# A change to a kernel

A Trainium2 kernel in raw Bass. Each change is traced through the code before it is run; then its result is given, and at the end why.

## The inputs

From the reference program:

~~~python
D_MODEL = 1024
BATCH = 1
SEQ = 256
DEPTH = 2
DEC_BATCH = 8
DEC_SEQ = 1
PAST_LEN = 256
PAGE_SIZE = 128
D_POOL = D_MODEL // 2
POOL_WINDOWS = (2, 4, 8, 16)
POOL_GROUP = D_POOL // len(POOL_WINDOWS)
POOL_HIST = max(POOL_WINDOWS) - 1
D_CONV = D_MODEL // 2
CONV_WIDTH = 3
HEAD_DIM = 64
N_HEADS = D_MODEL // HEAD_DIM
N_KV = 4
GROUP = N_HEADS // N_KV
D_ATTN = N_HEADS * HEAD_DIM
D_KV = N_KV * HEAD_DIM
ROT_DIM = HEAD_DIM // 4
ROPE_THETA = 500000.0
CMP_LEN = 32
CMP_STRIDE = 16
SEL_LEN = 64
N_SEL = 8
WINDOW = 512
Q_BLOCK = 64
FORCE_SCORE = 1.0e4
LN_EPS = 1e-5
ALPHA = (2 * DEPTH) ** 0.25
BETA = (8 * DEPTH) ** -0.25
IN_SIZES = (D_POOL, D_POOL,
            D_CONV, D_CONV, D_CONV, D_CONV,
            D_ATTN, D_KV, D_KV, D_KV, D_KV, D_KV, D_KV, 3 * N_HEADS, D_ATTN,
            3 * D_MODEL)
D_IN = sum(IN_SIZES)
kernel_name = 'nsa_pool_conv_gated_hybrid_step'
~~~

The reference program's inputs, by name, type and shape:

~~~text
x_prompt: float32 [1, 256, 1024]
x_sample: float32 [8, 1, 1024]
cache_k_cmp: float32 [2, 20, 128, 4, 64]
cache_v_cmp: float32 [2, 20, 128, 4, 64]
cache_k_sel: float32 [2, 20, 128, 4, 64]
cache_v_sel: float32 [2, 20, 128, 4, 64]
page_table: int32 [8, 2]
state_k_win: float32 [2, 8, 256, 4, 64]
state_v_win: float32 [2, 8, 256, 4, 64]
state_pool: float32 [2, 8, 15, 512]
state_conv: float32 [2, 8, 2, 512]
w_in: float32 [2, 1024, 9776]
pool_w: float32 [2, 4, 128, 128]
pool_scale: float32 [2, 512]
conv_w: float32 [2, 3, 512]
cmp_pe: float32 [2, 2, 32, 64]
cmp_w: float32 [2, 2, 2048, 64]
proj_a: float32 [2, 512, 1024]
proj_b: float32 [2, 512, 1024]
proj_c: float32 [2, 1024, 1024]
w_out: float32 [2, 1024, 1024]
ln_g: float32 [2, 1024]
ln_b: float32 [2, 1024]
~~~

## The kernel

This version passes the check below. Parts that the changes do not touch are left out, as marked.

~~~python
from contextlib import ExitStack
import numpy as np
import concourse.bass as bass
from concourse import mybir
F32 = mybir.dt.float32
F32R = mybir.dt.float32r
BF16 = mybir.dt.bfloat16
I32 = mybir.dt.int32
ALU = mybir.AluOpType
ACT = mybir.ActivationFunctionType
AX_X = mybir.AxisListType.X
P = 128
DEPTH = 2
D_MODEL = 1024
SEQ = 256
NB = 8
T = SEQ + NB
PAST = 256
KEYS = PAST + 1
HD = 64
HEADS = 16
PAIRS = HEADS // 2
GP = 2
R = 4
CT = 16
TAPS = 32
CMP_CACHED = NB * 2 * 4 * P // 2
CMP_OWN = 2 * 4 * SEQ // 2
NC = 15
KT8 = D_MODEL // P
ALPHA = (2 * DEPTH) ** 0.25
EPS = 1e-5
QK = HD ** -0.5
MASKED = -1.0e30
FLOOR = -1.0e29
WINDOWS = (2, 4, 8, 16)
HIST = 15
KC, VC, KS, KW, VS, VW, Q, NG = 0, 2, 4, 6, 8, 10, 12, 20
PU, CB, CC, CX, PZ, CZ, AZ = 21, 25, 29, 33, 37, 41, 45
KEPT = 53
LATE = 38
Y_A_HI, Y_B_HI, Y_C_HI, M_HI = VS, CZ, KC, AZ
LATE_PV = 46
ROPED = [KS, KS + 1, KW, KW + 1] + list(range(Q, Q + 8))
ROPE_PAIRS = [KS, KW] + list(range(Q, Q + 8, 2))
RING = 5
K_HI, Q_HI = 2, 6
WARM = 11
PRM = {}
# ... lines 50 to 54 left out
N_PRM = _at
CST = {}
# ... lines 57 to 63 left out
N_CST = _at
ST_PP, ST_PS, ST_CP, ST_CS, N_ST = 0, 60, 540, 548, 612
FIRST_TILES = [*range(KC, VS), *range(Q, NG + 1), *range(VS, Q), *range(NG + 1, 25)]
COMPRESS_STEPS = (
    {16: [("cmp_k", 0)], 18: [("cmp_sum", 0), ("cmp_v", 0)], 19: [("cmp_rope", 0)], 21: [("cmp_sum", 1)]},
    {13: [("cmp_k", 0)], 14: [("cmp_v", 0)], 16: [("cmp_sum", 0)], 18: [("cmp_sum", 1)], 19: [("cmp_rope", 0)]})
AFTER_PLACE = {
# ... lines 71 to 74 left out
AFTER_OUT = {1: [("shift", 0)], 3: [("square", 0), ("square", 1)], 4: [("square", 2), ("square", 3)],
             5: [("square", 4)], 6: [("square", 5)]}
def make_order(l):
    order = []
# ... lines 79 to 84 left out
    for p in range(PAIRS):
# ... lines 86 to 88 left out
        for g2 in range(2):
# ... lines 90 to 109 left out
            if u in POOL_AFTER:
                order.append(("pool", POOL_AFTER.index(u)))
    order += [("turn", HEADS - 2), ("one_cmp_scores", 0), ("one_scores", 0), ("dense", 41), ("turn", HEADS - 1),
              ("dense", 42), ("pv", PAIRS - 1), ("pv_out", PAIRS - 1), ("one_turn", 0), ("conv", 0), ("dense", 43), ("one_pv", 0), ("conv", 1),
              ("dense", 44), ("conv", 2), ("dense", 45), ("one_scores", 1), ("dense", 46), ("one_turn", 1),
# ... lines 115 to 117 left out
              ("dense", 52), ("y_high", 1), ("y_rest", 0), ("y_high", 2)]
    for n in range(3 * GATE_RING):
        order.append(("gate", n))
        order += [[("y_rest", 1), ("y_rest", 2), ("y", 3)], [("y_high", 3)], [("y_rest", 3), ("y", 4)],
                  [("y_high", 4)], [("y_rest", 4), ("y", 5)], [("y_high", 5)], [("y_rest", 5)], [], []][n]
    for i in range(KT8):
        if i >= GATE_RING:
            order += [("gate", 3 * i + j) for j in range(3)]
        order.append(("merge", i))
    for i in range(KT8):
        order += [("out", i)] + AFTER_OUT.get(i, [])
    if l == DEPTH - 1:
        return order + [("mean", 0), ("square", 6), ("square", 7), ("norm", 0)]
    order += [("pre_k", 0), ("pre_k", 1), ("pre_k", 2), ("mean", 0), ("pre_k", 3), ("square", 6), ("square", 7)]
    order += [("pre_k", t) for t in range(4, KT8)] + [("pre_v", t) for t in range(KT8)]
    return order + [("norm", 0)]
POOL_AFTER = (2, 3, 4, 6, 7, 9, 10, 12)
CMP_PV_AFTER = (3, 5)
GATE_RING = 3
COPIES = 4
SHIFT_AT = 2
Y_PARTS = [(CB, Y_B_HI, 4), (PU, Y_A_HI, 4)] + [(Q + 2 * n, Y_C_HI + 2 * n, 2) for n in range(4)]
ORDERS = [make_order(l) for l in range(DEPTH)]
STEPS = [(l, step, i) for l in range(DEPTH) for step, i in ORDERS[l]]
_silu = [s for s in ORDERS[0] if s[0] == "silu" or s[0] == "dense" and s[1] >= AZ]
SIGMOIDS, SIGMOIDS_BEFORE = len(_silu), {s: n + 1 for n, s in enumerate(_silu)}
SLOTS_OF_STEP = {"dense": 1, "cmp_k": 1, "cmp_v": 1, "gate": 1, "merge": 2, "out": 1, "pre_k": 1, "pre_v": 1}
COMPRESS = ("cmp_k", "cmp_v", "pre_k", "pre_v")
SLOT_OF, SLOTS, SPLIT_SLOTS = {}, 0, []
for _l, _step, _i in STEPS:
    if _step in SLOTS_OF_STEP and not (_step in ("pre_k", "pre_v") and _i):
        SLOT_OF[_l, _step, _i] = SLOTS
        if _step not in COMPRESS:
            SPLIT_SLOTS += range(SLOTS, SLOTS + SLOTS_OF_STEP[_step])
        SLOTS += SLOTS_OF_STEP[_step]
SPLIT_NO = {n: d for d, n in enumerate(SPLIT_SLOTS)}
SPLITS = len(SPLIT_SLOTS)
HI_RING = 3
D0, D1, SA, SB, PT0, PT1, OT, MI = range(8)
def banks_of(l, step, i):
    if step in ("pre_k", "pre_v"):
        return [] if i else [(PT0, PT1)[step == "pre_v"]]
    if l and step in ("cmp_k", "cmp_v"):
# ... lines 161 to 165 left out
    if step == "merge":
        return [SA, SB, PT0] if i % 2 == 0 else [PT1, OT, MI]
    if step == "out":
        return [(KEPT + 3 * KT8 + i) % 2]
    if step in ("turn", "cmp_pv"):
        return [PT0, PT1]
    if step == "scores":
        return [SA, SB, MI]
    if step == "pv":
        return [OT]
    if step == "mix":
        return [(SA, SB, PT0, PT1)[i]]
    if step == "v_rows":
        return [(PT0, PT1)[i]]
    if step == "one_scores":
        return [(SA, PT0)[i]]
    if step == "one_turn":
        return [(PT1, SB)[i]]
    if step == "one_pv":
        return [OT] if i else []
    return {"v_new": [OT], "cmp_k": [SA, SB], "gates": [MI],
            "cmp_v": [OT, PT0], "cmp_rope": [MI],
            "cmp_vrows": [SB], "cmp_scores": [SA], "cmp_back": [PT1], "cmp_turn": [PT0], "one_cmp_scores": [SB],
            "one_cmp_turn": [MI], "one_out": [MI]}.get(step, [])
def plan_fills():
    fill, total = {}, [0] * 8
    for l, step, i in STEPS:
        for j, b in enumerate(banks_of(l, step, i)):
            total[b] += 1
            fill[l, step, i, j] = (b, total[b])
    return fill
FILL = plan_fills()
BY_SLOT = set(SLOTS_OF_STEP)
def filled_count(l, step, i, j):
    bank, k = FILL[l, step, i, j]
    return bank, sum(1 for (_, s, _, _), (b, m) in FILL.items() if b == bank and m <= k and s not in BY_SLOT)
def plan_splits():
    split = {}
    for l, step, i in STEPS:
        if (l, step, i) in SLOT_OF and step not in COMPRESS:
            used = [SPLIT_NO[SLOT_OF[l, step, i] + j] for j in range(SLOTS_OF_STEP[step])]
            split[l, step, i] = [d + 2 for d in used if d + 2 < SPLITS]
    for l in range(DEPTH):
        for p in range(PAIRS):
            split[l, "scores", p] = split.pop((l, "dense", 25 + 2 * p))
        for n, tile in enumerate(FIRST_TILES):
            for step, i in COMPRESS_STEPS[l].get(n, []):
                if step in ("cmp_k", "cmp_v"):
                    split[l, step, i] = split.pop((l, "dense", FIRST_TILES[n + 1]))
        split[l, "norm", 0] = split[l, "out", KT8 - 1]
        split[l, "out", KT8 - 1], split[l, "out", KT8 - 2] = split[l, "out", KT8 - 2], []
    return split
SPLIT_AT = plan_splits()
SWAP_AFTER = {SLOT_OF[l, "dense", n + 1] + 1: (l, n) for l in range(DEPTH) for n in [KC, VC] + ROPE_PAIRS}
PARAMS_AT = {SLOT_OF[l, "dense", RING]: l for l in range(DEPTH)}
CROSS_AFTER = {SLOT_OF[l, step, 0] + l: (l, n) for l in range(DEPTH) for n, step in enumerate(("cmp_k", "cmp_v"))}
ROPE_Z = [0, 2, 0, 2, 4, 6]
VECTOR_STEPS = 100
def trunk(nc, x_in, weights, params, consts, pages, kcmp, vcmp, ksel, vsel, kwin, vwin,
          y_out, kv_out, state_out, kwin_out, vwin_out):
    n_pool = kcmp.shape[1]
    with ExitStack() as ctx:
        def sb(name, shape, dt=F32):
            return ctx.enter_context(nc.sbuf_tensor(name, shape, dt))
        def sem(name):
            return ctx.enter_context(nc.semaphore(name))
        bank = [ctx.enter_context(nc.psum_tensor(f"bank{b}", [P, 512], F32)) for b in range(8)]
        def shared(name, shape, at, dt=F32R):
            return nc.alloc_sbuf_tensor_at(name, shape, dt, offset=at)
        x_hi = sb("x_hi", [P, KT8, T], F32R)
# ... lines 236 to 245 left out
        ring_at = nc.sbuf_base
        ring = sb("ring", [P, RING, KT8, P])
        w_lo = shared("w_lo", [P, RING, KT8, P], ring_at)
        w_hi = sb("w_hi", [P, HI_RING, KT8, P], F32R)
        cache_a = sb("cache_a", [P, 10 * GP * PAST])
        cache_b = sb("cache_b", [P, 10 * GP * PAST])
        prm = sb("prm", [P, N_PRM])
        cst = sb("cst", [P, N_CST])
        page = sb("page", [1, NB * 2], I32)
        causal_b = sb("causal_b", [P, P], BF16)
        ident_b = sb("ident_b", [P, P], BF16)
        ones = sb("ones", [P, P])
        eps = sb("eps", [P, 1])
        v_rows = sb("v_rows", [P, 2, 4 * P])
        v_new_c = sb("v_new_c", [P, GP, 2, NB])
        v_new = sb("v_new", [2 * NB, GP * P])
        gate = sb("gate", [P, 99])
        gate_d = sb("gate_d", [P, NB, HEADS])
        kc_all = sb("kc_all", [P, GP, NB + 1, CT])
        vc_all = sb("vc_all", [P, GP, NB + 1, CT])
        vc_rep = sb("vc_rep", [P, GP, 8, CT])
        kc_bd = sb("kc_bd", [P, GP, 2, CT])
        vc_one = sb("vc_one", [P, GP, P])
        bias = sb("bias", [P, 2])
        tmp = sb("tmp", [P, 3, 288])
# ... lines 271 to 288 left out
        rstd = sb("rstd", [P, T])
        z_shift, z_sum, mean_sq = tmp[:, 0, 0:T], tmp[:, 1, 0:T], tmp[:, 2, 0:T]
        NE = HIST + SEQ
# ... lines 292 to 321 left out
        def c(name):
            at, n = CST[name]
            return cst[:, at:at + n]
        def pr(name, i=0, n=None):
            at, size = PRM[name]
            return prm[:, at + i:at + i + (size if n is None else n)]
        ident, perm = c("ident"), c("perm")
# ... lines 329 to 339 left out
        output_ready, last_ready, centered = sem("output_ready"), sem("last_ready"), sem("centered")
        scaled, residual = sem("scaled"), sem("residual")
# ... lines 342 to 362 left out
        k_new_ready = sem("k_new_ready")
        one_max_ready, one_exped, one_probs = sem("one_max_ready"), sem("one_exped"), sem("one_probs")
        sel_v_used = sem("sel_v_used")
        sigmoids = sem("sigmoids")
        pooled, convolved = sem("pooled"), sem("convolved")
        y_ready = sem("y_ready")
        y_hi_ready, y_split = sem("y_hi_ready"), sem("y_split")
        m_hi_ready, m_split = sem("m_hi_ready"), sem("m_split")
        merged, squared, std_ready = sem("merged"), sem("squared"), sem("std_ready")
        mean_ready, squared_sum = sem("mean_ready"), sem("squared_sum")
        shift_sum, shift_ready, shifted = sem("shift_sum"), sem("shift_ready"), sem("shifted")
        z_summed, squares_summed = sem("z_summed"), sem("squares_summed")
        mean_squared, var_ready = sem("mean_squared"), sem("var_ready")
        state_ready, state_staged = sem("state_ready"), sem("state_staged")
        pool_goes = sem("pool_goes")
        k_stored, v_stored, state_stored, win_copied, y_stored = (
            sem("k_stored"), sem("v_stored"), sem("state_stored"), sem("win_copied"), sem("y_stored"))
        block = ctx.enter_context(nc.Block())
        def wait_slot(eng, l, step, i, j=None):
            s = SLOT_OF[l, step, i] + (SLOTS_OF_STEP[step] - 1 if j is None else j)
            eng.wait_ge(slots_done, RING + s + 1)
        def wait_filled(eng, l, step, i, j=0):
            b, k = filled_count(l, step, i, j)
            eng.wait_ge(filled[b], k)
        def wait_emptied(eng, l, step, i, j=0):
            b, k = FILL[l, step, i, j]
            eng.wait_ge(emptied[b], k)
        @block.sync
        def _(sp):
            def load(row, i):
                return sp.dma_start(ring[:, i % RING, :, :], weights[row].rearrange("a p (k n) -> (a p) k n", k=KT8)
                                    ).then_inc(landed[i % RING], 16)
            def swap(l, first):
                for n in (first, first + 1):
                    wait_emptied(sp, l, "dense", n)
                if first in ROPE_PAIRS:
                    u = ROPE_PAIRS.index(first)
                    if u == 0:
                        sp.wait_ge(z_clear, 1)
                    if 2 <= u < 4:
                        sp.wait_ge(roped, l * len(ROPED) + 2 * (u - 1))
                    if u >= 4:
                        sp.wait_ge(cmp_swapped, 2 * l + u - 3)
                    dst = ROPE_Z[u]
                    for at in (0, 8, HD, HD + 8):
# ... lines 408 to 410 left out
                else:
                    if first == KC:
                        sp.wait_ge(z_clear, 1)
                    dst = 4 if first == KC else 6
                    for at in (0, HD):
                        sp.dma_start(z[HD - at:2 * HD - at, dst:dst + 2, 0:SEQ], h[at:at + HD, first:first + 2, 0:SEQ]
                                     ).then_inc(own_landed[first // VC], 16)
            def cross(l, which):
                for j in range(1 if l else 2):
                    wait_emptied(sp, l, ("cmp_k", "cmp_v")[which], 0, j)
                if l:
                    wait_emptied(sp, l - 1, ("pre_k", "pre_v")[which], 0)
                for at in (0, HD):
                    sp.dma_start(other[HD - at:2 * HD - at, which], halves[at:at + HD, which]
                                 ).then_inc(other_landed[which], 16)
            load(slice(0, 1), 0)
            for k in range(KT8 // 2):
                part = slice(2 * k, 2 * k + 2)
                sp.dma_start(m[:, part, :], x_in[:, part, :]).then_inc(x_loaded[k], 16)
            load(slice(1, 2), 1)
            for n in range(2, SLOTS):
                before = n - RING
                if before >= 0:
                    sp.wait_ge(slots_done, RING + before + 1)
                load(slice(n, n + 1), n)
                if before in SWAP_AFTER:
                    swap(*SWAP_AFTER[before])
                if before in CROSS_AFTER:
                    cross(*CROSS_AFTER[before])
                if n in PARAMS_AT:
                    l = PARAMS_AT[n]
                    sp.wait_ge(x_ready, (l + 1) * (KT8 // 2))
                    sp.dma_start(prm[:, :], params[l]).then_inc(params_loaded, 16)
            for k in range(KT8 // 2):
                part = slice(2 * k, 2 * k + 2)
                if k < KT8 // 2 - 1:
                    sp.wait_ge(output_ready, k + 1)
                else:
                    sp.wait_ge(last_ready, 1)
                sp.dma_start(y_out[:, part, :], m[:, part, :]).then_inc(y_stored, 16)
            sp.wait_ge(y_stored, KT8 // 2 * 16)
        @block.gpsimd
        def _(pool):
            pool.dma_start(page[:, :], pages).then_inc(pages_loaded, 16)
            pool.memset(ones[:, :], 1.0 / D_MODEL).then_inc(ones_ready, 1)
            pool.memset(eps[:, :], EPS)
            pool.memset(zf, 0.0).then_inc(z_clear, 1)
            for which in range(2):
                pool.memset(own_rows[which][:, :, 1, :], 0.0)
            for t in (kc_all, vc_all, kc_bd):
                dims = " ".join("abcd"[:len(t.shape) - 1])
                pool.memset(t[tuple(slice(None) for _ in t.shape)].rearrange(f"p {dims} -> p ({dims})"), 0.0)
            pool.memset(p_cmp[:, :], 0.0)
            pool.wait_ge(landed[RING - 1], 16)
            pool.dma_start(cst[:, :], consts).then_inc(consts_loaded, 16)
            pool.wait_ge(consts_loaded, 16)
            pool.tensor_copy(causal_b[:, :], c("causal"))
            pool.tensor_copy(ident_b[:, :], ident).then_inc(tables_ready, 1)
            pool.wait_ge(pages_loaded, 16)
            def load_pages(l, cache, dst_of, landed_sem):
                with pool.Fori(0, NB) as b:
                    for half in range(2):
                        pg = pool.value_load(page[0:1, bass.ds(b * 2 + half, 1)], min_val=0, max_val=n_pool - 1)
                        pool.dma_start(dst_of(b, half), cache[bass.ds(l, 1), bass.ds(pg, 1)].rearrange(
                            "a b p n -> (a b p) n" if len(cache.shape) == 4 else "a b p g n -> (a b p) g n")
                            ).then_inc(landed_sem, 16)
            def cmp_dst(view):
                return lambda b, half: view[:, bass.ds(b * 2 + half, 1), :].rearrange("p s t -> p (s t)")
            def go():
                pool.sem_inc(pool_goes, 1)
            for l in range(DEPTH):
                if l == 0:
                    pool.wait_ge(x_ready, KT8 // 2)
                    go()
                    load_pages(l, kcmp, cmp_dst(cmp_view[0]), cmp_k_landed)
                    load_pages(l, vcmp, cmp_dst(cmp_view[1]), cmp_v_landed)
# ... lines 487 to 490 left out
                pool.wait_ge(max_ready, l * HEADS + 2)
                wait_slot(pool, l, "cmp_k", 0)
                go()
                load_pages(l, ksel, lambda b, half: k_one[:, bass.ds(b, 1), :, half * P:half * P + P].rearrange(
# ... lines 495 to 549 left out
                if l + 1 < DEPTH:
                    wait_filled(pool, l, "one_scores", 1)
                    wait_emptied(pool, l, "merge", 0)
                    go()
                    load_pages(l + 1, kcmp, cmp_dst(cmp_view[0]), cmp_k_landed)
                    wait_filled(pool, l, "one_pv", 1)
                    go()
                    load_pages(l + 1, vcmp, cmp_dst(cmp_view[1]), cmp_v_landed)
                for i in range(1, KT8 - 1):
                    if i == 1:
                        pool.wait_ge(shifted, l + 1)
                    else:
                        wait_emptied(pool, l, "out", i)
                    go()
                    pool.tensor_tensor(z_sum, z_sum if i > 1 else z[:, 0, :], z[:, i, :], ALU.add).then_inc(z_summed, 1)
                    pool.wait_ge(squared, l * KT8 + i + 1)
                    go()
                    pool.tensor_tensor(h[:, 0, :], h[:, 0, :], h[:, i, :], ALU.add).then_inc(squares_summed, 1)
                    pool.wait_ge(z_summed, l * (KT8 - 2) + i)
                    pool.wait_ge(squares_summed, l * (KT8 - 2) + i)
            pool.wait_ge(win_copied, 2 * COPIES * DEPTH * 16)
            pool.wait_ge(k_stored, DEPTH * 16)
            pool.wait_ge(v_stored, DEPTH * 16)
            pool.wait_ge(state_stored, DEPTH * 16)
        @block.tensor
        def _(pe):
            pe.sem_inc(slots_done, RING)
            def keep_warm(times, columns):
                for n in range(times):
                    pe.matmul(bank[OT][:, 0:columns], ones[:, :], c("rope_c")[:, 0:columns] if columns > P else ones[:, :],
                              start=True, stop=True)
            pe.wait_ge(ones_ready, 1)
            keep_warm(WARM, P)
            for l in range(DEPTH):
                def weight(i):
                    s = i % RING
                    pe.wait_ge(landed[s], (i // RING + 1) * 16)
                    return ring[:, s]
                def split_weight_at(i):
                    d = SPLIT_NO[i]
                    pe.wait_ge(w_lo_ready, d + 1)
                    return w_hi[:, d % HI_RING], w_lo[:, i % RING]
                def out_bank(step, i, j=0):
                    b, k = FILL[l, step, i, j]
                    if k > 1:
                        pe.wait_ge(emptied[b], k - 1)
                    return bank[b]
                def done(ins, step, i, j=0):
                    b, _ = FILL[l, step, i, j]
                    ins.then_inc(filled[b], 1)
                def product(out, w, rhs, k0=0, kn=KT8, ready=None):
                    w_high, w_rest = w
                    for k in range(kn):
                        if ready:
                            ready(k)
                        high, rest = rhs(k)
                        pe.matmul(out, w_high[:, k0 + k, :], high, start=(k == 0), stop=False)
                        pe.matmul(out, w_rest[:, k0 + k, :], high, start=False, stop=False)
                        ins = pe.matmul(out, w_high[:, k0 + k, :], rest, start=False, stop=(k == kn - 1))
                    return ins
                def own_scores(out, n, keys):
                    for q in range(2):
                        for gp in range(GP):
                            for b4 in range(4):
                                b = 4 * q + b4
                                ins = pe.matmul(out[32 * b4:32 * b4 + 32, 0:n], q_pad[:, b, gp, :], keys(b, gp),
                                                start=(q == 0 and gp == 0), stop=(q == 1 and gp == 1),
                                                skip_group_check=True)
                    return ins
                def cached_tap(out, w, which, tap):
                    return pe.matmul(out[:, 0:CMP_CACHED // KT8].rearrange("p (n m) -> p n m", m=32), w[:, tap, :],
                                     tap_view[which][:, tap], start=(tap == 0), stop=(tap == KT8 - 1))
                def x_tile(k):
                    return x_hi[:, k, :], x_lo[:, k, :]
                for step, i in ORDERS[l]:
# ... lines 625 to 749 left out
                        def factors(rows, part):
                            q_high, k_high = z_r[rows, Q_HI + i % 2, :], z_r[rows, K_HI:K_HI + 4, :]
                            q_rest, k_rest = h_r[rows, tile, :], h_r[rows, KS:KS + 4, :]
                            return ((q_high, k_high), (q_rest, k_high), (q_high, k_rest))[part]
                        def late_scores(g2, br, part):
                            q_of, k_of = factors(slice(g2 * HD, g2 * HD + HD), part)
                            pe.matmul(late[g2][:, br * 2 * P:(br + 1) * 2 * P], q_of[:, P:2 * P],
                                      k_of[:, 2 * br + gp, 0:2 * P], start=(br == 0 and part == 0), stop=False,
                                      skip_group_check=True)
                        def early_scores(g2, part):
                            q_of, k_of = factors(slice(g2 * HD, g2 * HD + HD), part)
                            return pe.matmul(early[:, g2 * 2 * P:(g2 + 1) * 2 * P].rearrange("p (a n) -> p a n", a=2),
                                             q_of[:, 0:P], k_of[:, gp:gp + 3:2, 0:P],
                                             start=(g2 == 1 and part == 0), stop=False, skip_group_check=True)
                        def masked(bank_, parts, j):
                            done(pe.matmul(parts, ident_b[:, :],
                                           causal_b[:, :].unsqueeze(1).to_broadcast([P, parts.shape[1], P]),
                                           start=False, stop=True, skip_group_check=True), step, i, j)
# ... lines 768 to 904 left out
                    elif step == "out":
                        def merge_tile(k):
                            return h_r[:, M_HI + k, :], m_lo[:, k, :]
                        def shift_at(k):
                            if k == SHIFT_AT:
                                wait_emptied(pe, l, "out", 0)
                                pe.matmul(bank[SA][:, 0:T], ones[:, :], z[:, 0, :], start=True, stop=True
                                          ).then_inc(shift_sum, 1)
# ... lines 913 to 916 left out
                        elif i == 0:
                            outs = [out_bank(step, n)[:, 0:T] for n in range(2)]
                            ws = []
                            for ks in (range(0, KT8 - 1), range(KT8 - 1, KT8)):
                                for n in range(2):
                                    if n == len(ws):
                                        ws.append(split_weight_at(SLOT_OF[l, step, n]))
                                    for k in ks:
# ... lines 925 to 927 left out
                                        w_high, w_rest = ws[n]
                                        pe.matmul(outs[n], w_high[:, k, :], high, start=(k == 0), stop=False)
                                        pe.matmul(outs[n], w_rest[:, k, :], high, start=False, stop=False)
                                        ins = pe.matmul(outs[n], w_high[:, k, :], rest, start=False,
                                                        stop=(k == KT8 - 1))
                                    if k == KT8 - 1:
                                        ins.then_inc(slots_done, 1)
                    elif step == "square":
                        if i == KT8 - 2:
                            pe.wait_ge(squares_summed, (l + 1) * (KT8 - 2))
                            pe.matmul(bank[SB][:, 0:T], ones[:, :], h[:, 0, :], start=True, stop=False)
                        elif i == KT8 - 1:
                            pe.wait_ge(squared, (l + 1) * KT8)
                            pe.matmul(bank[SB][:, 0:T], ones[:, :], h[:, i, :], start=False, stop=True
                                      ).then_inc(squared_sum, 1)
                    elif step == "mean":
                        pe.wait_ge(shift_ready, l + 1)
                        pe.wait_ge(z_summed, l * (KT8 - 2) + KT8 - 2)
                        pe.matmul(bank[SA][:, 0:T], ones[:, :], z_sum, start=True, stop=False)
                        wait_emptied(pe, l, "out", KT8 - 1)
                        pe.matmul(bank[SA][:, 0:T], ones[:, :], z[:, KT8 - 1, :], start=False, stop=True
                                  ).then_inc(mean_ready, 1)
        @block.scalar
        def _(act):
            def round_weight(slot, d):
                act.activation(w_hi[:, d % HI_RING], ring[:, slot % RING], ACT.Copy).then_inc(w_hi_ready, 1)
            act.wait_ge(landed[0], 16)
            round_weight(0, 0)
            for k in range(KT8 // 2):
                act.wait_ge(x_loaded[k], 16)
                act.activation(x_hi[:, 2 * k:2 * k + 2, :], m[:, 2 * k:2 * k + 2, :], ACT.Copy
                               ).then_inc(x_hi_ready, 1)
            act.wait_ge(landed[1], 16)
            round_weight(1, 1)
            for l in range(DEPTH):
                def emptied_by(ins, step, i, j=0):
                    ins.then_inc(emptied[FILL[l, step, i, j][0]], 1)
                def cached_out(layer, step, which):
                    b = FILL[layer, step, 0, 0][0]
                    src = bank[b][:, :].rearrange("p (b t g n) -> p t b g n", b=NB, t=2, g=4)
                    for t in range(2):
                        ins = act.activation(halves[:, which, 0:NB, :, 8 * t:8 * t + 8], src[:, t], ACT.Copy)
                    ins.then_inc(emptied[b], 1)
                def round_next(step, i, which=None):
                    for n, d in enumerate(SPLIT_AT.get((l, step, i), [])):
                        if which is not None and n != which:
                            continue
                        slot = SPLIT_SLOTS[d]
                        act.wait_ge(landed[slot % RING], (slot // RING + 1) * 16)
                        if d >= HI_RING:
                            act.wait_ge(slots_done, RING + SPLIT_SLOTS[d - HI_RING] + 1)
                        round_weight(slot, d)
                for step, i in ORDERS[l]:
                    if step != "norm":
                        round_next(step, i)
                    if step == "dense":
# ... lines 984 to 989 left out
                        if i >= AZ:
                            act.activation(h[:, i, :], src, ACT.Sigmoid).then_inc(sigmoids, 1)
                        else:
                            if i == NG:
# ... lines 994 to 1071 left out
                    elif step == "one_cmp_scores":
                        act.wait_ge(one_max_ready, 3 * l + 1)
                        act.activation(p_cmp[:, 0:NC], bank[SB][:, 0:NC], ACT.Exp, bias=one_max[:, 2:3],
                                       accum_out=one_sum[:, 2:3]).then_inc(emptied[SB], 1)
                    elif step == "one_scores":
                        act.wait_ge(one_max_ready, 3 * l + 2 + i)
# ... lines 1078 to 1100 left out
                    elif step == "gate":
# ... lines 1102 to 1104 left out
                        wait_slot(act, l, step, i)
                        emptied_by(act.activation(g[:, tile % GATE_RING, j, :], bank[FILL[l, step, i, 0][0]][:, 0:T],
                                                  ACT.Sigmoid), step, i)
                    elif step == "merge":
                        act.wait_ge(merged, l * KT8 + i + 1)
                        act.activation(h_r[:, M_HI + i, :], m[:, i, :], ACT.Copy).then_inc(m_hi_ready, 1)
                    elif step == "shift":
                        act.wait_ge(shift_sum, l + 1)
                        act.activation(z_shift, bank[SA][:, 0:T], ACT.Copy, scale=float(KT8)).then_inc(shift_ready, 1)
                        act.activation(rstd[:, 0:1], eps[:, :], ACT.Sqrt)
                    elif step == "square":
                        if i < 2:
                            act.wait_ge(shifted, l + 1)
                        else:
                            wait_emptied(act, l, "out", i)
                        act.activation(h[:, i, :], z[:, i, :], ACT.Square).then_inc(squared, 1)
                    elif step == "norm":
                        act.wait_ge(mean_ready, l + 1)
                        act.activation(mean_sq, bank[SA][:, 0:T], ACT.Square).then_inc(mean_squared, 1)
                        act.wait_ge(var_ready, l + 1)
                        act.activation(rstd[:, :], rstd[:, :], ACT.Sqrt, bias=eps[:, :]).then_inc(std_ready, 1)
                        round_next(step, i)
                        for n in range(KT8 - 2 if l == DEPTH - 1 else KT8):
                            if n % 2 == 0:
                                act.wait_ge(scaled, l * 4 + n // 2 + 1)
                            if l == DEPTH - 1:
                                ins = act.activation(m[:, n, :], z[:, n, :], ACT.Identity, bias=pr("ln_b", n, 1),
                                                     scale=pr("ln_g", n, 1))
                            else:
                                ins = act.activation(x_hi[:, n, :], z[:, n, :], ACT.Identity, bias=pr("ln_b", n, 1))
                            if n % 2:
                                ins.then_inc(output_ready if l == DEPTH - 1 else x_hi_ready, 1)
        @block.vector
        def _(dve):
            def rest_of_weight(slot, d):
                dve.tensor_tensor(w_lo[:, slot % RING], ring[:, slot % RING], w_hi[:, d % HI_RING].bitcast(F32),
                                  ALU.subtract).then_inc(w_lo_ready, 1)
            def rest_of_input(k):
                dve.tensor_tensor(x_lo[:, 2 * k:2 * k + 2, :], m[:, 2 * k:2 * k + 2, :],
                                  x_hi[:, 2 * k:2 * k + 2, :].bitcast(F32), ALU.subtract).then_inc(x_ready, 1)
            dve.wait_ge(w_hi_ready, 1)
            rest_of_weight(0, 0)
            for k in range(KT8 // 2):
# ... lines 1148 to 1151 left out
            for l in range(DEPTH):
                steps = [0]
                def link(ins):
                    steps[0] += 1
                    ins.then_inc(vector_step, 1)
                    dve.wait_ge(vector_step, l * VECTOR_STEPS + steps[0])
                def emptied_by(ins, step, i, j=0):
                    ins.then_inc(emptied[FILL[l, step, i, j][0]], 1)
                    wait_emptied(dve, l, step, i, j)
                def rest_next(step, i, which=None):
                    for n, d in enumerate(SPLIT_AT.get((l, step, i), [])):
                        if which is not None and n != which:
                            continue
                        dve.wait_ge(w_hi_ready, d + 1)
                        rest_of_weight(SPLIT_SLOTS[d], d)
                for step, i in ORDERS[l]:
# ... lines 1168 to 1272 left out
                    elif step == "cmp_back":
# ... lines 1274 to 1285 left out
                        dve.tensor_tensor(cs[:, :, :], cs[:, :, :], c_max[:, :].unsqueeze(2).to_broadcast([P, 32, CT]),
                                          ALU.subtract).then_inc(cmp_shifted, 1)
                        dve.wait_ge(cmp_shifted, l + 1)
                    elif step == "k_split":
                        dve.wait_ge(k_stored, (l + 1) * 16)
                        dve.wait_ge(k_hi_ready, l + 1)
                        dve.tensor_tensor(h_r[:, KS:KS + 4, 0:SEQ], h[:, KS:KS + 4, 0:SEQ],
                                          z_r[:, K_HI:K_HI + 4, 0:SEQ].bitcast(F32), ALU.subtract).then_inc(k_split, 1)
                    elif step == "q_split":
                        dve.wait_ge(q_hi_ready, l * PAIRS + i + 1)
                        dve.tensor_tensor(h_r[:, Q + i, 0:SEQ], h[:, Q + i, 0:SEQ],
                                          z_r[:, Q_HI + i % 2, 0:SEQ].bitcast(F32), ALU.subtract).then_inc(q_split, 1)
                    elif step == "cmp_sums":
                        dve.wait_ge(cmp_exped, l + 1)
                        link(dve.tensor_reduce(c_sum[:, :], cs[:, :, :], AX_X, ALU.add))
                        link(dve.tensor_scalar(c_sum[:, :], c_sum[:, :], 1e-30, None, ALU.max))
                        link(dve.reciprocal(c_sum[:, :], c_sum[:, :]))
                        wait_emptied(dve, l, "gates", 0)
                        link(dve.tensor_tensor(c_sum[:, :].rearrange("p (q n) -> p q n", q=2),
                                               c_sum[:, :].rearrange("p (q n) -> p q n", q=2),
# ... lines 1306 to 1309 left out
                    elif step == "scores":
# ... lines 1311 to 1314 left out
                        dve.tensor_reduce(u_max[:, :, 2:4], bank[MI][:, :].rearrange("p (g a n) -> p g a n", g=2, a=2),
                                          AX_X, ALU.max, negate=True).then_inc(max_ready, 1)
                        wait_filled(dve, l, step, i, 1)
                        dve.tensor_reduce(u_max[:, 1, 0:2], bank[SB][:, :].rearrange("p (a n) -> p a n", a=2),
                                          AX_X, ALU.max, negate=True).then_inc(max_ready, 1)
                        dve.wait_ge(max_ready, l * HEADS + 2 * i + 2)
                    elif step == "exp":
                        if i % 2 == 0:
                            rest_next("scores", i // 2)
                    elif step == "scale":
                        if i == HEADS // 2:
                            wait_slot(dve, l, "cmp_k", 0)
                            dve.tensor_copy(k_one[:, :, :, PAST], h[:, KS:KS + 2, SEQ:T].rearrange("p g b -> p b g")
                                            ).then_inc(k_new_ready, 1)
# ... lines 1329 to 1484 left out
                    elif step == "y_rest":
                        lo, hi, tiles = Y_PARTS[i]
                        dve.wait_ge(y_hi_ready, len(Y_PARTS) * l + i + 1)
                        dve.tensor_tensor(h_r[:, lo:lo + tiles, :], h[:, lo:lo + tiles, :],
                                          h_r[:, hi:hi + tiles, :].bitcast(F32), ALU.subtract).then_inc(y_split, 1)
                    elif step == "merge":
                        rest_next(step, i, 0)
# ... lines 1492 to 1517 left out
                    elif step == "out":
                        if i == 2:
                            dve.wait_ge(shift_ready, l + 1)
                            dve.tensor_tensor(z[:, 0:2, :], z[:, 0:2, :], z_shift.unsqueeze(1).to_broadcast([P, 2, T]),
                                              ALU.subtract).then_inc(shifted, 1)
                            dve.wait_ge(shifted, l + 1)
                        psum = bank[FILL[l, step, i, 0][0]][:, 0:T]
# ... lines 1525 to 1533 left out
                    elif step == "norm":
                        def center(first, n):
                            part = z[:, first:first + n, :]
                            dve.tensor_tensor(part, part, bank[SA][:, 0:T].unsqueeze(1).to_broadcast([P, n, T]),
                                              ALU.subtract).then_inc(centered, 1)
                        if l == DEPTH - 1:
                            dve.wait_ge(mean_squared, l + 1)
                            center(0, 2)
                        dve.wait_ge(mean_squared, l + 1)
                        dve.wait_ge(squared_sum, l + 1)
                        dve.tensor_tensor(rstd[:, :], bank[SB][:, 0:T], mean_sq, ALU.subtract).then_inc(var_ready, 1)
                        dve.wait_ge(var_ready, l + 1)
                        if l == DEPTH - 1:
                            center(2, 2)
                        else:
                            center(0, 4)
                        dve.wait_ge(centered, 2 * l + (2 if l == DEPTH - 1 else 1))
                        dve.wait_ge(std_ready, l + 1)
                        link(dve.reciprocal(rstd[:, :], rstd[:, :]))
                        dve.wait_ge(state_stored, (l + 1) * 16)
                        for k in range(4):
                            if k == 2:
                                center(4, 4)
                                dve.wait_ge(centered, 2 * l + (3 if l == DEPTH - 1 else 2))
                            if l == DEPTH - 1:
                                part = z[:, 2 * k:2 * k + 2, :]
                                dve.tensor_tensor(part, part, rstd[:, :].unsqueeze(1).to_broadcast([P, 2, T]), ALU.mult
                                                  ).then_inc(scaled, 1)
                                continue
                            for n in (2 * k, 2 * k + 1):
                                ins = dve.scalar_tensor_tensor(out=z[:, n, :], in0=z[:, n, :],
                                                               scalar=pr("ln_g", n, 1), in1=rstd[:, :],
                                                               op0=ALU.mult, op1=ALU.mult)
                            ins.then_inc(scaled, 1)
                        if l == DEPTH - 1:
                            dve.wait_ge(scaled, (l + 1) * 4)
                            for n in (KT8 - 2, KT8 - 1):
                                ins = dve.tensor_scalar(m[:, n, :], z[:, n, :], pr("ln_g", n, 1), pr("ln_b", n, 1),
                                                        ALU.mult, ALU.add)
                            ins.then_inc(last_ready, 1)
                            break
                        dve.wait_ge(scaled, (l + 1) * 4)
                        rest_next(step, i)
                        for k in range(4):
                            dve.wait_ge(x_hi_ready, (l + 1) * 4 + k + 1)
                            for n in (2 * k, 2 * k + 1):
                                ins = dve.scalar_tensor_tensor(out=x_lo[:, n, :], in0=z[:, n, :],
                                                               scalar=pr("ln_b", n, 1),
                                                               in1=x_hi[:, n, :].bitcast(F32),
                                                               op0=ALU.add, op1=ALU.subtract)
                            ins.then_inc(x_ready, 1)
                        dve.wait_ge(x_ready, (l + 2) * 4)
                assert steps[0] == VECTOR_STEPS, f"VECTOR_STEPS is {steps[0]}"
def _constants():
    t = {k: np.zeros((P, n), np.float32) for k, (_, n) in CST.items()}
# ... lines 1589 to 1628 left out
def kernel(**inputs):
# ... lines 1630 to 1632 left out
    D = DEPTH
    def tiles(w):
        _, kk, n = w.shape
        return w.reshape(D, kk // P, P, n // P, P).transpose(0, 3, 2, 1, 4).reshape(D, n // P, P, kk // P * P)
# ... lines 1637 to 1642 left out
    def part(name, n):
        return w_in[:, :, at[name]:at[name] + n]
# ... lines 1645 to 1662 left out
    def by_part(v, n):
        return v.reshape(D, n, P).transpose(0, 2, 1)
# ... lines 1665 to 1674 left out
    def cache_cols(v):
        return v.reshape(D, pool_n, P, GP, P).transpose(0, 1, 4, 3, 2)
    def cache_chunks(v):
        return v.reshape(D, pool_n, KT8, 2, KT8, 4, HD).transpose(0, 1, 3, 6, 4, 5, 2).reshape(D, pool_n, P, 4 * HD)
# ... lines 1679 to 1690 left out
    for name in arrays:
        arrays[name] = np.ascontiguousarray(arrays[name])
        args.append(nc.dram_tensor(name + "_dram", arrays[name].shape, mybir.dt.from_np(arrays[name].dtype),
                                   kind="ExternalInput").ap())
    for name, shape in outs.items():
        args.append(nc.dram_tensor(name + "_dram", shape, F32, kind="ExternalOutput").ap())
# ... lines 1697 to 1703 left out
    def p_of(v):
        return v[:, 0:SEQ].reshape(D, 1, SEQ, 4, HD)
    def s_of(v):
        return v[:, SEQ:T].reshape(D, NB, 1, 4, HD)
# ... lines 1708 to 1720 left out
~~~

## The check

Each version is built for the chip and then run in the instruction-level simulator with its race detector on. The run must end, and the outputs must be finite and agree with the reference within bounds. A version can fail by a data race, a semaphore race, a deadlock, NaN or inf, wrong values, a read of memory that it has not written, or a refusal by the build. The simulator fills memory that was never written with NaN and refuses most reads of bytes that still belong to an earlier tile.

## Change 1, to the kernel above

~~~diff
--- before.py
+++ after.py
@@ -127,7 +127,7 @@
     for i in range(KT8):
         order += [("out", i)] + AFTER_OUT.get(i, [])
     if l == DEPTH - 1:
-        return order + [("mean", 0), ("square", 6), ("square", 7), ("norm", 0)]
+        return order + [("mean", 0), ("square", 6), ("square", 7), ("centre", 0), ("norm", 0)]
     order += [("pre_k", 0), ("pre_k", 1), ("pre_k", 2), ("mean", 0), ("pre_k", 3), ("square", 6), ("square", 7)]
     order += [("pre_k", t) for t in range(4, KT8)] + [("pre_v", t) for t in range(KT8)]
     return order + [("norm", 0)]
@@ -183,7 +183,7 @@
         return [(PT1, SB)[i]]
     if step == "one_pv":
         return [OT] if i else []
-    return {"v_new": [OT], "cmp_k": [SA, SB], "gates": [MI],
+    return {"v_new": [OT], "cmp_k": [SA, SB], "gates": [MI], "centre": [PT0, PT1],
             "cmp_v": [OT, PT0], "cmp_rope": [MI],
             "cmp_vrows": [SB], "cmp_scores": [SA], "cmp_back": [PT1], "cmp_turn": [PT0], "one_cmp_scores": [SB],
             "one_cmp_turn": [MI], "one_out": [MI]}.get(step, [])
@@ -220,7 +220,7 @@
 PARAMS_AT = {SLOT_OF[l, "dense", RING]: l for l in range(DEPTH)}
 CROSS_AFTER = {SLOT_OF[l, step, 0] + l: (l, n) for l in range(DEPTH) for n, step in enumerate(("cmp_k", "cmp_v"))}
 ROPE_Z = [0, 2, 0, 2, 4, 6]
-VECTOR_STEPS = 100
+VECTOR_STEPS = 99
 def trunk(nc, x_in, weights, params, consts, pages, kcmp, vcmp, ksel, vsel, kwin, vwin,
           y_out, kv_out, state_out, kwin_out, vwin_out):
     n_pool = kcmp.shape[1]
@@ -255,6 +255,8 @@
         causal_b = sb("causal_b", [P, P], BF16)
         ident_b = sb("ident_b", [P, P], BF16)
         ones = sb("ones", [P, P])
+        less_ones = sb("less_ones", [P, P])
+        mean_copy = sb("mean_copy", [P, T])
         eps = sb("eps", [P, 1])
         v_rows = sb("v_rows", [P, 2, 4 * P])
         v_new_c = sb("v_new_c", [P, GP, 2, NB])
@@ -372,6 +374,8 @@
         mean_ready, squared_sum = sem("mean_ready"), sem("squared_sum")
         shift_sum, shift_ready, shifted = sem("shift_sum"), sem("shift_ready"), sem("shifted")
         z_summed, squares_summed = sem("z_summed"), sem("squares_summed")
+        rstd_ready, mean_copied, pool_centered, pool_scaled = (
+            sem("rstd_ready"), sem("mean_copied"), sem("pool_centered"), sem("pool_scaled"))
         mean_squared, var_ready = sem("mean_squared"), sem("var_ready")
         state_ready, state_staged = sem("state_ready"), sem("state_staged")
         pool_goes = sem("pool_goes")
@@ -445,8 +449,8 @@
                 part = slice(2 * k, 2 * k + 2)
                 if k < KT8 // 2 - 1:
                     sp.wait_ge(output_ready, k + 1)
-                else:
-                    sp.wait_ge(last_ready, 1)
+                if k >= KT8 // 2 - 2:
+                    sp.wait_ge(last_ready, k - KT8 // 2 + 3)
                 sp.dma_start(y_out[:, part, :], m[:, part, :]).then_inc(y_stored, 16)
             sp.wait_ge(y_stored, KT8 // 2 * 16)
         @block.gpsimd
@@ -461,6 +465,7 @@
                 dims = " ".join("abcd"[:len(t.shape) - 1])
                 pool.memset(t[tuple(slice(None) for _ in t.shape)].rearrange(f"p {dims} -> p ({dims})"), 0.0)
             pool.memset(p_cmp[:, :], 0.0)
+            pool.memset(less_ones[:, :], -1.0 / D_MODEL)
             pool.wait_ge(landed[RING - 1], 16)
             pool.dma_start(cst[:, :], consts).then_inc(consts_loaded, 16)
             pool.wait_ge(consts_loaded, 16)
@@ -567,6 +572,18 @@
                     pool.tensor_tensor(h[:, 0, :], h[:, 0, :], h[:, i, :], ALU.add).then_inc(squares_summed, 1)
                     pool.wait_ge(z_summed, l * (KT8 - 2) + i)
                     pool.wait_ge(squares_summed, l * (KT8 - 2) + i)
+            pool.wait_ge(mean_copied, 1)
+            for n in (KT8 - 2, KT8 - 1):
+                if n == KT8 - 1:
+                    wait_filled(pool, DEPTH - 1, "centre", 0, 1)
+                    pool.wait_ge(squared_sum, DEPTH)
+                go()
+                pool.tensor_tensor(z[:, n, :], z[:, n, :], mean_copy[:, :], ALU.subtract).then_inc(pool_centered, 1)
+            pool.wait_ge(rstd_ready, DEPTH)
+            for n in (KT8 - 2, KT8 - 1):
+                pool.wait_ge(pool_centered, n - KT8 + 3)
+                go()
+                pool.tensor_tensor(z[:, n, :], z[:, n, :], rstd[:, :], ALU.mult).then_inc(pool_scaled, 1)
             pool.wait_ge(win_copied, 2 * COPIES * DEPTH * 16)
             pool.wait_ge(k_stored, DEPTH * 16)
             pool.wait_ge(v_stored, DEPTH * 16)
@@ -940,6 +957,12 @@
                             pe.wait_ge(squared, (l + 1) * KT8)
                             pe.matmul(bank[SB][:, 0:T], ones[:, :], h[:, i, :], start=False, stop=True
                                       ).then_inc(squared_sum, 1)
+                    elif step == "centre":
+                        for j in range(2):
+                            out = out_bank(step, i, j)[:, 0:T]
+                            pe.matmul(out, ident, z[:, 4 + j, :], start=True, stop=False)
+                            pe.matmul(out, less_ones[:, :], z_sum, start=False, stop=False)
+                            done(pe.matmul(out, less_ones[:, :], z[:, KT8 - 1, :], start=False, stop=True), step, i, j)
                     elif step == "mean":
                         pe.wait_ge(shift_ready, l + 1)
                         pe.wait_ge(z_summed, l * (KT8 - 2) + KT8 - 2)
@@ -1121,10 +1144,12 @@
                     elif step == "norm":
                         act.wait_ge(mean_ready, l + 1)
                         act.activation(mean_sq, bank[SA][:, 0:T], ACT.Square).then_inc(mean_squared, 1)
+                        if l == DEPTH - 1:
+                            act.activation(mean_copy[:, :], bank[SA][:, 0:T], ACT.Copy).then_inc(mean_copied, 1)
                         act.wait_ge(var_ready, l + 1)
                         act.activation(rstd[:, :], rstd[:, :], ACT.Sqrt, bias=eps[:, :]).then_inc(std_ready, 1)
                         round_next(step, i)
-                        for n in range(KT8 - 2 if l == DEPTH - 1 else KT8):
+                        for n in range(KT8 - 3 if l == DEPTH - 1 else KT8):
                             if n % 2 == 0:
                                 act.wait_ge(scaled, l * 4 + n // 2 + 1)
                             if l == DEPTH - 1:
@@ -1132,7 +1157,7 @@
                                                      scale=pr("ln_g", n, 1))
                             else:
                                 ins = act.activation(x_hi[:, n, :], z[:, n, :], ACT.Identity, bias=pr("ln_b", n, 1))
-                            if n % 2:
+                            if n % 2 or l == DEPTH - 1 and n == KT8 - 4:
                                 ins.then_inc(output_ready if l == DEPTH - 1 else x_hi_ready, 1)
         @block.vector
         def _(dve):
@@ -1549,12 +1574,22 @@
                             center(0, 4)
                         dve.wait_ge(centered, 2 * l + (2 if l == DEPTH - 1 else 1))
                         dve.wait_ge(std_ready, l + 1)
-                        link(dve.reciprocal(rstd[:, :], rstd[:, :]))
+                        dve.reciprocal(rstd[:, :], rstd[:, :]).then_inc(rstd_ready, 1)
+                        dve.wait_ge(rstd_ready, l + 1)
                         dve.wait_ge(state_stored, (l + 1) * 16)
                         for k in range(4):
-                            if k == 2:
+                            if k == 2 and l < DEPTH - 1:
                                 center(4, 4)
-                                dve.wait_ge(centered, 2 * l + (3 if l == DEPTH - 1 else 2))
+                                dve.wait_ge(centered, 2 * l + 2)
+                            if l == DEPTH - 1 and k == 3:
+                                continue
+                            if l == DEPTH - 1 and k == 2:
+                                for n in (2 * k, 2 * k + 1):
+                                    wait_filled(dve, l, "centre", 0, n - 4)
+                                    src = bank[FILL[l, "centre", 0, n - 4][0]][:, 0:T]
+                                    ins = dve.tensor_tensor(z[:, n, :], src, rstd[:, :], ALU.mult)
+                                ins.then_inc(scaled, 1)
+                                continue
                             if l == DEPTH - 1:
                                 part = z[:, 2 * k:2 * k + 2, :]
                                 dve.tensor_tensor(part, part, rstd[:, :].unsqueeze(1).to_broadcast([P, 2, T]), ALU.mult
@@ -1566,11 +1601,14 @@
                                                                op0=ALU.mult, op1=ALU.mult)
                             ins.then_inc(scaled, 1)
                         if l == DEPTH - 1:
-                            dve.wait_ge(scaled, (l + 1) * 4)
-                            for n in (KT8 - 2, KT8 - 1):
+                            dve.wait_ge(scaled, l * 4 + 3)
+                            for n in range(KT8 - 3, KT8):
+                                if n > KT8 - 3:
+                                    dve.wait_ge(pool_scaled, n - KT8 + 3)
                                 ins = dve.tensor_scalar(m[:, n, :], z[:, n, :], pr("ln_g", n, 1), pr("ln_b", n, 1),
                                                         ALU.mult, ALU.add)
-                            ins.then_inc(last_ready, 1)
+                                if n != KT8 - 2:
+                                    ins.then_inc(last_ready, 1)
                             break
                         dve.wait_ge(scaled, (l + 1) * 4)
                         rest_next(step, i)
~~~

### Trace

1. The hunks, in order.
- `make_order`: layer 1 gains `("centre", 0)` between `("square", 7)` and `("norm", 0)`.
- `banks_of`: centre gets [PT0, PT1].
- `VECTOR_STEPS` goes from 100 to 99.
- New SBUF `less_ones` [P, P] and `mean_copy` [P, T], and four semaphores.
- SP: the y_out part for k=2 also waits for `last_ready`, and k=3 waits for a higher value.
- Pool: a memset of `less_ones`, and a tail that centres and scales z tiles 6 and 7.
- PE: six matmuls for centre.
- ACT: a second read of `bank[SA]` into `mean_copy`, and its output loop shrinks to 5 tiles.
- DVE: reciprocal signals `rstd_ready`, `center(4, 4)` runs for layer 0 only, tiles 4 and 5 are scaled out of PSUM, and tiles 5, 6 and 7 are finished on DVE.

2. Fill bookkeeping. Centre appears once, as the last fill of PT0 and PT1. `out_bank` waits for `emptied[b] >= k-1`; the previous fills are merge 6 (PT0) and merge 7 (PT1). The emptying lines of merge are left out; in layer 0 the same fills must be counted, because layer 1 waits on them. `"centre"` is not in `BY_SLOT`, so `filled_count` counts it, and `done` increments `filled[b]` once per bank. Nobody needs a later emptied count. The slot and split tables do not see the step.

3. Does PE read settled operands? Tiles z4 and z5 were written by DVE at out 4 and 5. z7 is covered by `wait_emptied(pe, l, "out", KT8 - 1)` in mean, which precedes centre on PE. `z_sum` is covered by `z_summed >= 6+6 = 12`. `ident` and z are fp32, as in the existing z and ones matmuls. T=264 columns of fp32 take 1056 bytes, within one bank. The start/stop flags are True/False, False/False, False/True per bank, one group in each. The value is z[4+j] minus (sum of z_sum and z7)/1024, which is the centred tile.

4. Who writes `less_ones` first? Pool's memset precedes its tensor_copy with `tables_ready`, and precedes every `z_summed` increment by program order on Pool. PE waits on `z_summed` 12 before reading it. Pool also passed many later waits in between, including waits for its own tensor_tensor results. Finite data at the read; the bytes are written.

5. DVE against PE on z4 and z5. For n=4, `wait_filled(dve, l, "centre", 0, 0)` is met after the third PT0 matmul, so PE has read z4; the PT1 group reads z5, `z_sum` and z7 only. For n=5 the wait is on PT1. DVE reads PT0 while PE may write PT1, which are different banks. One PSUM input and one SBUF input are legal for DVE. That place is in order.

6. Pool on z6. Readers of z6 are ACT's square 6 and Pool's own sum. Pool earlier waited for `squared >= 8+7 = 15` and `z_summed >= 12`. PE never reads z6 directly. Writer out 6 was waited for by `wait_emptied(pool, l, "out", i)`. Pool on z7 waits for centre PT1, the last PE read, and for `squared_sum >= 2`, which follows `squared >= 16`, so ACT's square 7 is done. Both are ordered.

7. Pool scaling. `rstd_ready` reaches 1 in layer 0 and 2 in layer 1; Pool waits for 2. `pool_centered` waits are 1 for n=6 and 2 for n=7, each after the matching increment. Those are increments of one engine. `rstd` is not written after the reciprocal, so DVE and Pool only read it together. Pool touches no PSUM, since the mean is taken from `mean_copy` after `mean_copied >= 1`.

8. Counts on DVE. `centered`: layer 0 gives 2, layer 1 gives 2, and the wait is 2·1+2 = 4. For layer 0 at k=2 the wait is 2. `scaled`: 4 in layer 0, then 5, 6, 7; DVE waits for 1·4+3 = 7, ACT waits for 5, 6, 7 at n=0, 2, 4. The k=3 trip continues with no increment and nobody waits for 8. `link` lost one call per layer, hence 99.

9. Outputs. ACT writes m0 to m4; `output_ready` rises after n=1, n=3 and n=4 (KT8-4), total 3. DVE writes m5, then waits `pool_scaled` 1 and 2 for m6 and m7, with `last_ready` raised after n=5 and n=7. SP: k=2 waits for `output_ready` 3 and `last_ready` 1, k=3 for `last_ready` 2. Tiles 4 and 5 are complete for k=2. No cycle: Pool needs only ACT, PE and DVE results that precede its own.

10. The new PSUM access on ACT. The order there is:
`act.activation(mean_sq, bank[SA][:, 0:T], ACT.Square).then_inc(mean_squared, 1)` and next `act.activation(mean_copy[:, :], bank[SA][:, 0:T], ACT.Copy).then_inc(mean_copied, 1)`.
On DVE in layer 1: `dve.wait_ge(mean_squared, l + 1)` and `center(0, 2)`, whose operand is `bank[SA][:, 0:T]`. Does anything keep the two apart? `mean_squared` reaches 2 when the Square ends. At that moment ACT may start the Copy and DVE may start center(0, 2), both on bank SA, all four quadrants, 264 columns. DVE has no wait on `mean_copied`; only Pool has. `var_ready` runs from DVE to ACT after `center(0, 2)`, so it does not order the Copy before it.

11. Is read against read a conflict? The Trainium skill's PSUM page states that two engines on one bank and quadrant collide, reads against reads included, with ScalarE-read beside VectorE-read raising PSUM_COLLISION and returning wrong data. Before the change the single ACT read of SA ended before DVE was let through by `mean_squared`, so the readers were apart. The added Copy opens the overlap. `center(2, 2)` waits for `squared_sum` and `var_ready`, neither of which names the Copy either.

12. Space: the added SBUF is 512 + 1056 bytes per partition; the total cannot be formed from the printed lines. Four semaphores are few beside the 256 on the core, of which some are reserved.

13. Weighing. Counts, fills, and z hazards close. The open fault is ACT's `mean_copy` read of SA beside DVE's `center(0, 2)` of SA, released by the same `mean_squared` value. It involves no bytes being written, so how strictly the detector treats two readers decides; by the hardware rule it is a bank conflict. The forecast is a bank conflict in the last layer's norm, with a pass as the main alternative.

Verdict before the run: it fails with a data race (chance of passing: 42 in 100).

### Result

The version failed with a data race.

~~~text
PsumBankConflict: PSUM bank conflict (core 0): DVE READ(bank2) and the earlier Activation READ(bank2) both use PSUM bank 2, partitions 0-31, and nothing orders them: the earlier instruction is Activation instruction #652 and engine DVE is only synchronized with Activation instructions through #651.
Prior Instruction I-9600 : ACT Activation out=[dt.float32@mean_copy_set:[[264, 128], [1, 264]]] in=[dt.float32@bank2_set:[[512, 128], [1, 264]], 0, 1, 0] func=ActivationFunctionType.Copy  update:S[mean_copied]++1
Current Instruction I-11807 : DVE TensorTensor wait:S[mean_squared]>=2 out=[dt.float32@z_set:[[2112, 128], [1, 528]]] in=[dt.float32@z_set:[[2112, 128], [1, 528]], dt.float32@bank2_set:[[512, 128], [0, 2], [1, 264]]] op=AluOpType.subtract  update:S[centered]++1
~~~

## Trying a fix

Step 10 found this fault. Bank 2 is SA: Activation #652 is the `mean_copy` Copy, #651 is the Square behind `mean_squared` >= 2, and the DVE TensorTensor is `center(0, 2)`. It needs a wait on `mean_copied`, placed there to leave every other consumer alone.

~~~diff
--- before.py
+++ after.py
@@ -1564,4 +1564,5 @@
                         if l == DEPTH - 1:
                             dve.wait_ge(mean_squared, l + 1)
+                            dve.wait_ge(mean_copied, 1)
                             center(0, 2)
                         dve.wait_ge(mean_squared, l + 1)
~~~

The Copy raises `mean_copied` to 1 on completion, so `center(0, 2)` and every later DVE read of SA follow it. ACT reaches the Copy after `mean_ready` and needs no further DVE result, so no cycle appears. The wait changes no count and no space. The remaining risk is a second fault in the new Pool tail or the centre matmuls, hidden until now; steps 3 to 9 found none, so a pass is likely. Chance of passing: 85 in 100.

The patched version passed the check.

The pass confirms that the missing order was the fault and that nothing behind it fails the check; the patched version was not run on a chip. The patch cures it and keeps the whole change. It gives up only the overlap of the Copy with `center(0, 2)`, which the bank does not allow. In the last layer, raising `mean_squared` on the Copy instead of the Square could be another place to mend, with Pool's wait moved to `mean_squared` if `mean_copied` is no longer raised; that was not run.

## Why change 1 failed

The deciding rule is on the Trainium skill's PSUM page: two engines may not access one bank and quadrant at once, and two reads count. Before the change the Square was ACT's last read of SA in norm, so `mean_squared` covered it. `center(2, 2)` was exposed too, since `var_ready` comes from DVE itself. By that page an overlap on a chip raises PSUM_COLLISION and mostly returns wrong data (not run).

The trace in hindsight. The forecast was right, and step 10 decided it. The pass of the patched version agrees with steps 3 to 9, which found no other fault.

Step 13's doubt, "how strictly the detector treats two readers decides", is settled: it reports two unordered reads of one bank and quadrant by different engines. Step 2 rested on merge's left-out emptying lines, and step 3 on the left-out lines of out for the writes of z4 and z5. The first failure tested neither; the patched version ran through both and passed.

To carry over. When an engine gains a second PSUM read after the instruction whose semaphore releases another engine onto the same bank, check that the other engine's wait covers the new read as well; two reads of one bank and quadrant by different engines also need an order.
